# A change to a kernel

A Trainium2 kernel in Tile. Each change is traced through the code before it is run; then its result is given, and at the end why.

## The inputs

From the reference program:

~~~python
D_MODEL = 2048
BATCH = 1
SEQ = 256
DEPTH = 1
SB_HEADS = 8
SB_HEAD_DIM = 128
SB_WIDTH = SB_HEADS * SB_HEAD_DIM
SB_BLOCK = 128
SSD_D_INNER = 2048
SSD_HEAD_DIM = 64
SSD_HEADS = SSD_D_INNER // SSD_HEAD_DIM
SSD_GROUPS = 8
SSD_HEADS_PER_GROUP = SSD_HEADS // SSD_GROUPS
SSD_STATE = 128
SSD_CONV = 4
SSD_CHUNK = 256
SSD_CONV_CH = SSD_D_INNER + 2 * SSD_GROUPS * SSD_STATE
MEM_LEN = 256
MEM_HEADS = 4
MEM_HEAD_DIM = 256
MEM_WIDTH = MEM_HEADS * MEM_HEAD_DIM
N_BRANCHES = 3
NORM_EPS = 1e-6
IN_SPLITS = (SB_WIDTH, SB_WIDTH, SB_WIDTH, SB_WIDTH,
             SSD_D_INNER, SSD_CONV_CH, SSD_HEADS,
             MEM_WIDTH, MEM_WIDTH,
             N_BRANCHES * D_MODEL)
IN_WIDTH = sum(IN_SPLITS)
kernel_name = 'hybrid_stickbreak_ssd_memory_gated'
_drawn_inputs = setup_inputs
def setup_inputs(seed: int = 0) -> dict:
    key = jax.random.key(seed)
    ks = jax.random.split(key, 20)
    def dense(k, fan_in, fan_out):
        return jax.random.normal(k, (DEPTH, fan_in, fan_out), jnp.float32) * fan_in ** -0.5
    def gain(k, dim):
        return 1.0 + 0.02 * jax.random.normal(k, (DEPTH, dim), jnp.float32)
    dt0 = jnp.exp(jax.random.uniform(ks[8], (DEPTH, SSD_HEADS), jnp.float32,
                                     float(np.log(1e-3)), float(np.log(1e-1))))
    dt_bias = dt0 + jnp.log(-jnp.expm1(-dt0))
    a_log = jnp.log(jax.random.uniform(ks[9], (DEPTH, SSD_HEADS), jnp.float32, 1.0, 16.0))
    return {
        'x': jax.random.normal(ks[0], (BATCH, SEQ, D_MODEL), jnp.float32),
        'mem': jax.random.normal(ks[1], (BATCH, MEM_LEN, D_MODEL), jnp.float32),
        'norm_w': gain(ks[2], D_MODEL),
        'mem_norm_w': gain(ks[3], D_MODEL),
        'w_in': dense(ks[4], D_MODEL, IN_WIDTH),
        'b_gate': 0.01 * jax.random.normal(ks[5], (DEPTH, N_BRANCHES * D_MODEL), jnp.float32),
        'conv_w': jax.random.normal(ks[6], (DEPTH, SSD_CONV, SSD_CONV_CH), jnp.float32) * SSD_CONV ** -0.5,
        'conv_b': 0.01 * jax.random.normal(ks[7], (DEPTH, SSD_CONV_CH), jnp.float32),
        'dt_bias': dt_bias,
        'a_log': a_log,
        'd_skip': 1.0 + 0.1 * jax.random.normal(ks[10], (DEPTH, SSD_HEADS), jnp.float32),
        'ssd_norm_w': gain(ks[11], SSD_D_INNER),
        'w_mem_kv': dense(ks[12], D_MODEL, 2 * MEM_WIDTH),
        'w_branch_sb': dense(ks[13], SB_WIDTH, D_MODEL),
        'w_branch_ssd': dense(ks[14], SSD_D_INNER, D_MODEL),
        'w_branch_mem': dense(ks[15], MEM_WIDTH, D_MODEL),
        'w_out': dense(ks[16], D_MODEL, D_MODEL),
        'final_norm_w': 1.0 + 0.02 * jax.random.normal(ks[17], (D_MODEL,), jnp.float32),
    }
def setup_inputs(seed=0):
    import zlib
    import numpy as np
    out = dict(_drawn_inputs(seed))
    spreads = {}
    factors = {'norm_w': 3.555,
     'mem_norm_w': 8.0,
     'b_gate': 26.698,
     'conv_b': 58.076,
     'ssd_norm_w': 48.512,
     'final_norm_w': 8.01,
     'd_skip': 8.0}
    for name, (base, spread) in spreads.items():
        noise = np.random.default_rng([zlib.crc32(name.encode()), seed]).standard_normal(out[name].shape)
        drawn = base * np.exp(spread * noise) if base else spread * noise
        out[name] = __import__('jax').numpy.asarray(drawn.astype(out[name].dtype))
    for name, factor in factors.items():
        out[name] = (out[name] * factor).astype(out[name].dtype)
    return out
~~~

## The kernel

This version passes the check below. Lines that stand in the diff are not repeated here, as marked.

~~~python
import math
from collections import deque
from contextlib import ExitStack
import concourse.bass as bass
import concourse.tile as tile
from concourse import mybir
from concourse.masks import make_identity
from concourse._compat import with_exitstack
F32 = mybir.dt.float32
F32R = mybir.dt.float32r
AF = mybir.ActivationFunctionType
ALU = mybir.AluOpType
AX = mybir.AxisListType
P = 128
D = 2048
T = 256
NKT = D // P
GW = 512
KC = 2
EPS = 1e-6
RAWB = 4
NEG = -1.0e30
SB_HEADS = 8
MEM_HEADS = 4
SSD_GROUPS = 8
SSD_HEADS = 32
C_SBQ, C_SBK, C_SBV, C_SBZ = 0, 1024, 2048, 3072
C_SSDZ, C_XBC, C_DT = 4096, 6144, 10240
C_MEMQ, C_MEMZ, C_GATE = 10272, 11296, 12320
@with_exitstack
def trunk_kernel(
    ctx: ExitStack,
    tc: tile.TileContext,
    x, mem, norm_w, mem_norm_w, w_in, b_gate, conv_w, conv_b, dt_bias, a_log,
    d_skip, ssd_norm_w, w_mem_kv, w_branch_sb, w_branch_ssd, w_branch_mem,
    w_out, final_norm_w, out,
):
    nc = tc.nc
    const = ctx.enter_context(tc.tile_pool(name="const", bufs=1))
    big = ctx.enter_context(tc.tile_pool(name="big", bufs=16))
    stage = ctx.enter_context(tc.tile_pool(name="stage", bufs=3))
    tmp = ctx.enter_context(tc.tile_pool(name="tmp", bufs=2))
    sm = ctx.enter_context(tc.tile_pool(name="sm", bufs=4))
    dram = ctx.enter_context(tc.tile_pool(name="dram", bufs=1, space=bass.MemoryType.DRAM))
    psA = ctx.enter_context(tc.tile_pool(name="psA", bufs=4, space=bass.MemoryType.PSUM))
    psB = ctx.enter_context(tc.tile_pool(name="psB", bufs=4, space=bass.MemoryType.PSUM))
    cnt = [0]
    def nm(s):
        cnt[0] += 1
        return f"{s}_{cnt[0]}"
    def slot(shape, dt=F32, n="slot"):
        return big.tile(shape, dt, tag="slot", name=nm(n))
    def t4(shape, n="t4"):
        return tmp.tile(shape, F32, tag="t4", name=nm(n), bufs=3)
    def ta(shape, n):
        return tmp.tile(shape, F32, tag="ta", name=nm(n), bufs=3)
    def tb(shape, n):
        return tmp.tile(shape, F32, tag="tb", name=nm(n), bufs=4)
    def tq(shape, n):
        return tmp.tile(shape, F32, tag="tq", name=nm(n), bufs=2)
    def small(shape, n="small"):
        return sm.tile(shape, F32, tag="small", name=nm(n), bufs=12)
# ... lines 63 to 73 stand in the diff
    ones = const.tile([P, P], F32, name="ones")
# ... lines 75 to 87 stand in the diff
    lower = const.tile([P, P], F32, name="lower")
    nc.gpsimd.affine_select(out=lower, in_=ones, compare_op=ALU.is_ge, fill=0.0,
                            base=0, pattern=[[1, P]], channel_multiplier=-1)
    smask = const.tile([P, 3, P], F32, name="smask")
    nc.gpsimd.memset(smask, 0.0)
    for i in (0, 2):
        nc.gpsimd.affine_select(out=smask[:, i], in_=smask[:, 1], compare_op=ALU.is_gt,
                                fill=NEG, base=0, pattern=[[1, P]], channel_multiplier=-1)
    dmask = const.tile([P, P], F32, name="dmask")
    nc.gpsimd.affine_select(out=dmask, in_=smask[:, 1], compare_op=ALU.is_ge,
                            fill=NEG, base=0, pattern=[[1, P]], channel_multiplier=-1)
    hrow = const.tile([P, 3, SSD_HEADS], F32, name="hrow")
    for i, v in enumerate((dt_bias, a_log, d_skip)):
        nc.scalar.dma_start(hrow[:, i], v.partition_broadcast(P))
# ... lines 102 to 108 stand in the diff
        m = small([P, k], "ms")
        nc.gpsimd.tensor_scalar(m, ss, 1.0 / n, EPS, ALU.mult, ALU.add)
        nc.gpsimd.tensor_tensor(dst, m, mhalf[:, 0:k], ALU.pow)
    def split(hi, lo, src, scale=None):
        h32 = hi.bitcast(F32)
        if scale is None:
            nc.scalar.activation(hi, src, AF.Copy)
            nc.vector.tensor_tensor(lo, src, h32, ALU.subtract)
        else:
            nc.scalar.activation(hi, src, AF.Copy, scale=scale)
            nc.vector.scalar_tensor_tensor(lo, src, scale, h32, ALU.mult, ALU.subtract)
    class Cols:
        def __init__(self, nk, n):
            self.hi = [slot([P, 8, T], F32R, n + "h") for _ in range(nk // 8)]
# ... lines 123 to 184 stand in the diff
                nc.scalar.activation(dst[:, t, c0:c0 + GW], acc[t], AF.Copy,
                                     scale=scales[:, t:t + 1])
# ... lines 187 to 196 stand in the diff
        for j in range(2):
            for t in range(2):
                nc.tensor.transpose(ps[:, j, t * P:(t + 1) * P],
                                    rows[t][:, (k0 + j) * P:(k0 + j + 1) * P], ident)
# ... lines 201 to 215 stand in the diff
    xrows, xload = load_rows(x, "xrows")
    ss_m = const.tile([P, 2, 4], F32, name="ss_m")
    ss_x = const.tile([P, 2, 4], F32, name="ss_x")
# ... lines 219 to 260 stand in the diff
        for t in range(2):
            for d in range(2):
                nc.tensor.matmul(lg[:, t], qM[:, 2 * h + d, t * P:(t + 1) * P],
                                 kT[:, 2 * h + d], start=(d == 0), stop=(d == 1))
        yield
        mx = small([P, 2], "mx")
        nc.vector.tensor_reduce(mx, lg, AX.X, ALU.max)
        nmx = small([P, 2], "nmx")
# ... lines 269 to 279 stand in the diff
            for t in range(2):
                nc.tensor.transpose(pp[:, m, t * P:(t + 1) * P], pr[:, t, m * P:(m + 1) * P],
                                    ident)
        pT = tb([P, 2, T], "mpT")
# ... lines 284 to 329 stand in the diff
        nc.vector.tensor_tensor(z, r, r, ALU.mult)
        nc.vector.tensor_scalar(po, z, 2.0 / 19.0, 2.0 / 17.0, ALU.mult, ALU.add)
# ... lines 332 to 355 stand in the diff
        nc.tensor.matmul(lg[:, 0:256], kS[:, h, 0:P], qS[:, h], start=True, stop=True)
# ... lines 357 to 367 stand in the diff
        cu = bank([P, 3 * P], "scu")
        nc.tensor.matmul(cu[:, 0:128], upper, sp[:, 0:128], start=True, stop=True)
        nc.tensor.matmul(cu[:, 128:256], upper, sp[:, 128:256], start=True, stop=False)
        nc.tensor.matmul(cu[:, 128:256], ones, sp[:, 256:384], start=False, stop=True)
# ... lines 372 to 396 stand in the diff
            for t in range(2):
                nc.scalar.activation(zD[t][:, c0:c0 + GW], acc[t], AF.Copy,
                                     scale=rs_x[:, t:t + 1])
        return evac
# ... lines 401 to 443 stand in the diff
        xp = bank([P, 2, T], "xp")
        for b in range(2):
            i = 2 * g + b
            for t in range(2):
                nc.tensor.transpose(xp[:, t, b * P:(b + 1) * P],
                                    cT[i // 8][:, i % 8, t * P:(t + 1) * P], ident)
        acb = []
        for j in range(2):
            a = ta([P, 2, T], "acb")
            nc.sync.dma_start(a, acT[4 * g + 2 * j:4 * g + 2 * j + 2].partition_broadcast(P))
            acb.append(a)
        yield
        xn = tb([P, 2, T], "xn")
        nc.scalar.activation(xn, xp, AF.Copy)
        xs = tb([P, 2, T], "xs")
        xn4 = xn.rearrange("p t (h c) -> p t h c", c=64)
        for t in range(2):
            nc.gpsimd.tensor_tensor(xs.rearrange("p t (h c) -> p t h c", c=64)[:, t], xn4[:, t],
                                    dts[:, t, heads].unsqueeze(2).to_broadcast([P, 4, 64]),
                                    ALU.mult)
            nc.gpsimd.tensor_tensor(xn4[:, t], xn4[:, t],
                                    drow[:, heads].unsqueeze(2).to_broadcast([P, 4, 64]),
                                    ALU.mult)
        cb = bank([P, 3 * P], "cb")
        bT, cTT = cT[2], cT[3]
        nc.tensor.matmul(cb[:, 0:256], bT[:, g, 0:P], cTT[:, g], start=True, stop=True)
        nc.tensor.matmul(cb[:, 256:384], bT[:, g, P:T], cTT[:, g, P:T], start=True, stop=True)
        yield
        y = bank([P, 2, T], "y")
        for j in range(2):
            d = t4([P, 2, 3 * P], "dec")
            a = acb[j]
            am = tq([P, 2, T], "am")
            a4 = a.rearrange("p h (q t) -> p (h q) t", t=P)
            nc.gpsimd.tensor_tensor(am.rearrange("p h (q t) -> p (h q) t", t=P), a4,
                                    dmask.unsqueeze(1).to_broadcast([P, 4, P]), ALU.add)
            for e in range(2):
                hd = 4 * g + 2 * j + e
                n0, n1 = nac[:, 0, hd:hd + 1], nac[:, 1, hd:hd + 1]
                nc.scalar.activation(d[:, e, 0:P], am[:, e, 0:P], AF.Exp, bias=n0)
                nc.scalar.activation(d[:, e, P:T], a[:, e, P:T], AF.Exp, bias=n0)
                nc.scalar.activation(d[:, e, T:T + P], am[:, e, P:T], AF.Exp, bias=n1)
            nc.vector.tensor_tensor(d, d, cb.unsqueeze(1).to_broadcast([P, 2, 3 * P]), ALU.mult)
            yield
            for e in range(2):
                xc = slice((2 * j + e) * 64, (2 * j + e + 1) * 64)
                nc.tensor.matmul(y[:, 0, xc], d[:, e, 0:P], xs[:, 0, xc], start=True, stop=True)
                nc.tensor.matmul(y[:, 1, xc], d[:, e, P:T], xs[:, 0, xc], start=True, stop=False)
                nc.tensor.matmul(y[:, 1, xc], d[:, e, T:T + P], xs[:, 1, xc], start=False,
                                 stop=True)
            yield
        nc.vector.tensor_tensor(xn, y, xn, ALU.add)
        ss = small([P, 2], "gss")
        for t in range(2):
            nc.gpsimd.tensor_tensor(xn[:, t], xn[:, t], zD[t][:, cs], ALU.mult)
            nc.scalar.activation(xs[:, t], xn[:, t], AF.Square, accum_out=ss[:, t:t + 1])
        rs = small([P, 2], "grs")
        rsqrt_mean(rs, ss, T, 2)
# ... lines 502 to 527 stand in the diff
    def branch_evac(br, g, sig):
        cs = slice(g * GW, (g + 1) * GW)
        def evac(acc):
            for t in range(2):
                if br == 0:
                    nc.vector.tensor_tensor(merged[t][:, cs], acc[t], sig[:, t], ALU.mult)
                else:
                    nc.vector.tensor_tensor(sig[:, t], acc[t], sig[:, t], ALU.mult)
# ... lines 536 to 551 stand in the diff
        if br == 2:
# ... lines 553 to 570 stand in the diff
    ssy = const.tile([P, 2, 4], F32, name="ssy")
    def out_half(t, g, acc, xr):
        cs = slice(g * GW, (g + 1) * GW)
        nc.vector.tensor_tensor(yo[t][:, cs], acc, xr, ALU.add)
        junk = tq([P, GW], "junk")
        nc.scalar.activation(junk, yo[t][:, cs], AF.Square, accum_out=ssy[:, t, g:g + 1])
        if g < 3:
            nc.gpsimd.tensor_tensor(yo[t][:, cs], yo[t][:, cs], fw[:, cs], ALU.mult)
    def x_chunk(g):
        xr = t4([P, 2, GW], "xr")
        nc.scalar.dma_start(
            xr, x[:, g * GW:(g + 1) * GW].rearrange("(t p) n -> p t n", p=P))
        return xr
    def out_evac(g):
        xr = x_chunk(g)
        def evac(acc):
            for t in range(2):
                out_half(t, g, acc[t], xr[:, t])
        return evac
    for g in range(3):
        gemm(mT[0], NKT, w_out, g * GW, out_evac(g))
    g = 3
    xr = x_chunk(g)
    his, los = [], []
    for k0 in range(0, NKT, KC):
        if k0 % 4 == 0:
            his.append(slot([P, 4, GW], F32R, "wlh"))
            los.append(slot([P, 4, GW], F32R, "wll"))
        raw = load_chunk(w_out, g * GW, GW, k0, KC)
        split(his[-1][:, k0 % 4:k0 % 4 + KC], los[-1][:, k0 % 4:k0 % 4 + KC], raw)
    for t in range(2):
        acc = psA.tile([P, GW], F32, tag="acc", name=nm("acc"))
        tt = slice(t * P, (t + 1) * P)
        for kt in range(NKT):
            lh, ll = mT[0].at(kt)
            wh, wl = his[kt // 4][:, kt % 4], los[kt // 4][:, kt % 4]
            nc.tensor.matmul(acc, lh[:, tt], wh, start=(kt == 0), stop=False)
            nc.tensor.matmul(acc, lh[:, tt], wl, start=False, stop=False)
            nc.tensor.matmul(acc, ll[:, tt], wh, start=False, stop=(kt == NKT - 1))
        out_half(t, g, acc, xr[:, t])
        s1 = small([P, 1], "fs")
        nc.vector.tensor_reduce(s1, ssy[:, t], AX.X, ALU.add)
        rs = small([P, 1], "frs")
        rsqrt_mean(rs, s1, D, 1)
        for q in (3, 0, 1, 2):
            cs = slice(q * GW, (q + 1) * GW)
            if q == 3:
                nc.vector.scalar_tensor_tensor(yo[t][:, cs], yo[t][:, cs], rs, fw[:, cs],
                                               ALU.mult, ALU.mult)
            elif q == 1:
                nc.vector.tensor_scalar(yo[t][:, cs], yo[t][:, cs], rs, None, ALU.mult)
            else:
                nc.scalar.activation(yo[t][:, cs], yo[t][:, cs], AF.Copy, scale=rs)
            eng = nc.sync if q % 2 else nc.scalar
            eng.dma_start(out[t * P:(t + 1) * P, cs], yo[t][:, cs])
_INS = ['x', 'mem', 'norm_w', 'mem_norm_w', 'w_in', 'b_gate', 'conv_w', 'conv_b', 'dt_bias',
        'a_log', 'd_skip', 'ssd_norm_w', 'w_mem_kv', 'w_branch_sb', 'w_branch_ssd',
        'w_branch_mem', 'w_out', 'final_norm_w']
_OUT = ((T, D), 'float32')
def kernel(**inputs):
    import numpy as _np
    import concourse.bacc as _bacc
    from concourse.bass_utils import run_bass_kernel_spmd as _run
    nc = _bacc.Bacc("TRN2", target_bir_lowering=False, num_devices=1)
    arrays, args = {}, []
    for name in _INS:
        a = _np.ascontiguousarray(inputs[name])
        if name != 'final_norm_w':
            a = a.reshape(a.shape[1:])
        arrays[f"in_{name}_dram"] = a
        args.append(nc.dram_tensor(f"in_{name}_dram", a.shape, mybir.dt.from_np(a.dtype),
                                   kind="ExternalInput").ap())
    o = nc.dram_tensor("out_0_dram", _OUT[0], F32, kind="ExternalOutput").ap()
    with tile.TileContext(nc) as tc:
        trunk_kernel(tc, *args, o)
    r = _run(nc, [arrays], core_ids=[0])
    return r.results[0]["out_0_dram"].reshape(1, T, D)
~~~

## The check

Each version is built for the chip and then run in the instruction-level simulator with its race detector on. The run must end, and the outputs must be finite and agree with the reference within bounds. A version can fail by a data race, a semaphore race, a deadlock, NaN or inf, wrong values, a read of memory that it has not written, or a refusal by the build. The simulator fills memory that was never written with NaN and refuses most reads of bytes that still belong to an earlier tile. Tile gives a tile its slot at its first write; tiles of one tag take their slots in the order in which the code first writes them, while other ready work may be reordered; a deadlock over slots is found when the kernel is built.

## Change 1, to the kernel above

~~~diff
--- before.py
+++ after.py
@@ -63,11 +63,12 @@
     def bank(shape, n="bank"):
         return psB.tile(shape, F32, tag="bank", name=nm(n))
     vrows_a = tb([P, P], "vrows_a")
-    vrows_b = tb([80, P], "vrows_b")
-    nc.scalar.dma_start(vrows_b[0:16], mem_norm_w.rearrange("(r c) -> r c", c=P))
-    nc.scalar.dma_start(vrows_b[16:32], norm_w.rearrange("(r c) -> r c", c=P))
-    nc.scalar.dma_start(vrows_b[32:48], ssd_norm_w.rearrange("(r c) -> r c", c=P))
-    nc.scalar.dma_start(vrows_b[48:80], conv_b.rearrange("(r c) -> r c", c=P))
+    vrows_b = tb([64, P], "vrows_b")
+    vrows_m = tb([16, P], "vrows_m")
+    nc.scalar.dma_start(vrows_m, mem_norm_w.rearrange("(r c) -> r c", c=P))
+    nc.scalar.dma_start(vrows_b[0:16], norm_w.rearrange("(r c) -> r c", c=P))
+    nc.scalar.dma_start(vrows_b[16:32], ssd_norm_w.rearrange("(r c) -> r c", c=P))
+    nc.scalar.dma_start(vrows_b[32:64], conv_b.rearrange("(r c) -> r c", c=P))
     nc.scalar.dma_start(vrows_a, conv_w.rearrange("j (r c) -> (j r) c", c=P))
     ident = const.tile([P, P], F32, name="ident")
     make_identity(nc, ident)
@@ -75,13 +76,13 @@
     nc.gpsimd.memset(ones, 1.0)
     mhalf = const.tile([P, 8], F32, name="mhalf")
     nc.gpsimd.memset(mhalf, -0.5)
-    vecs = const.tile([P, 80], F32, name="vecs")
+    memw = const.tile([P, 16], F32, name="memw")
+    vecs = const.tile([P, 64], F32, name="vecs")
     convw = const.tile([P, 4, 32], F32, name="convw")
-    vp = bank([P, 512], "vp")
-    nc.tensor.transpose(vp[:, 0:80], vrows_b, ident[0:80, 0:80])
-    nc.vector.tensor_copy(vecs, vp[:, 0:80])
-    memw, normw = vecs[:, 0:16], vecs[:, 16:32]
-    ssdw, convb = vecs[:, 32:48], vecs[:, 48:80]
+    normw, ssdw, convb = vecs[:, 0:16], vecs[:, 16:32], vecs[:, 32:64]
+    vp = bank([P, 16], "vp")
+    nc.tensor.transpose(vp, vrows_m, ident[0:16, 0:16])
+    nc.vector.tensor_copy(memw, vp)
     upper = const.tile([P, P], F32, name="upper")
     nc.gpsimd.affine_select(out=upper, in_=ones, compare_op=ALU.is_gt, fill=0.0,
                             base=0, pattern=[[-1, P]], channel_multiplier=1)
@@ -102,7 +103,8 @@
     dtb, arow, drow = hrow[:, 0], hrow[:, 1], hrow[:, 2]
     rs_mem = const.tile([P, 2], F32, name="rs_mem")
     rs_x = const.tile([P, 2], F32, name="rs_x")
-    rs_q = const.tile([P, 2], F32, name="rs_q")
+    rbc_m = const.tile([P, T], F32, name="rbc_m")
+    rbc_x = const.tile([P, T], F32, name="rbc_x")
     dts = const.tile([P, 2, SSD_HEADS], F32, name="dts")
     nac = const.tile([P, 2, SSD_HEADS], F32, name="nac")
     def rsqrt_mean(dst, ss, n, k):
@@ -123,62 +125,77 @@
             self.lo = [slot([P, 8, T], F32R, n + "l") for _ in range(nk // 8)]
         def at(self, kt):
             return self.hi[kt // 8][:, kt % 8], self.lo[kt // 8][:, kt % 8]
-    background = deque()
-    def pump(n=1):
-        for _ in range(n):
-            if not background:
+    lanes = [deque(), deque()]
+    post = deque()
+    turn = [0]
+    def advance(lane):
+        while lane:
+            try:
+                next(lane[0])
                 return
-            g = background.popleft()
-            try:
-                next(g)
-                background.insert(min(1, len(background)), g)
             except StopIteration:
-                pass
+                lane.popleft()
+    def pump():
+        turn[0] += 1
+        if post:
+            post.popleft()()
+        advance(lanes[turn[0] % 2])
     def drain():
-        while background:
+        while lanes[0] or lanes[1] or post:
             pump()
     def load_chunk(w, c0, width, k0, kc):
         raw = stage.tile([P, kc, width], F32, tag="raw", name=nm("raw"), bufs=RAWB)
         nc.sync.dma_start(
             raw, w[k0 * P:(k0 + kc) * P, c0:c0 + width].rearrange("(k p) n -> p k n", p=P))
         return raw
-    def gemm(lhs, nk, w, c0, evac, width=GW, kc=KC, before=None, pumps=1):
+    def gemm(lhs, nk, w, c0, evac, cols=False, before=None, pumps=True):
         acc = [psA.tile([P, GW], F32, tag="acc", name=nm("acc")) for _ in range(2)]
-        for k0 in range(0, nk, kc):
+        for k0 in range(0, nk, KC):
             if before is not None:
                 before(k0)
-            raw = load_chunk(w, c0, width, k0, kc)
-            wh = stage.tile([P, kc, width], F32R, tag="wh", name=nm("wh"))
-            wl = stage.tile([P, kc, width], F32R, tag="wl", name=nm("wl"))
+            raw = load_chunk(w, c0, GW, k0, KC)
+            wh = stage.tile([P, KC, GW], F32R, tag="wh", name=nm("wh"))
+            wl = stage.tile([P, KC, GW], F32R, tag="wl", name=nm("wl"))
             split(wh, wl, raw)
-            for j in range(kc):
+            for j in range(KC):
                 kt = k0 + j
                 lh, ll = lhs.at(kt)
+                first, last = kt == 0, kt == nk - 1
+                if cols:
+                    for b in range(4):
+                        a = acc[b // 2][:, (b % 2) * T:(b % 2 + 1) * T]
+                        bs = slice(b * P, (b + 1) * P)
+                        nc.tensor.matmul(a, wh[:, j, bs], lh, start=first and b % 2 == 0,
+                                         stop=False, skip_group_check=True)
+                        nc.tensor.matmul(a, wh[:, j, bs], ll, start=False, stop=False,
+                                         skip_group_check=True)
+                        nc.tensor.matmul(a, wl[:, j, bs], lh, start=False, stop=last,
+                                         skip_group_check=True)
+                    continue
                 for t in range(2):
-                    a = acc[t][:, 0:width]
+                    a = acc[t]
                     tt = slice(t * P, (t + 1) * P)
-                    nc.tensor.matmul(a, lh[:, tt], wh[:, j], start=(kt == 0), stop=False)
+                    nc.tensor.matmul(a, lh[:, tt], wh[:, j], start=first, stop=False)
                     nc.tensor.matmul(a, lh[:, tt], wl[:, j], start=False, stop=False)
-                    nc.tensor.matmul(a, ll[:, tt], wh[:, j], start=False, stop=(kt == nk - 1))
-            pump(pumps)
+                    nc.tensor.matmul(a, ll[:, tt], wh[:, j], start=False, stop=last)
+            if pumps:
+                pump()
+        if cols:
+            acc = [a.rearrange("p (b t) -> p b t", t=T) for a in acc]
         evac(acc)
-    def natural(acc, scales):
-        n = t4([P, 2, GW], "nat")
-        for t in range(2):
-            nc.scalar.activation(n[:, t], acc[t], AF.Copy, scale=scales[:, t:t + 1])
-        return n
-    def to_cols(dst, b0, scales):
+    def to_cols(dst, b0, scale):
         def evac(acc):
-            n = natural(acc, scales)
             for pr in range(2):
-                ps = bank([P, 2, T], "tc")
-                for b in range(2):
-                    for t in range(2):
-                        blk = (2 * pr + b) * P
-                        nc.tensor.transpose(ps[:, b, t * P:(t + 1) * P],
-                                            n[:, t, blk:blk + P], ident)
-                nc.vector.tensor_copy(dst[:, b0 + 2 * pr:b0 + 2 * pr + 2], ps)
+                nc.vector.tensor_tensor(dst[:, b0 + 2 * pr:b0 + 2 * pr + 2], acc[pr],
+                                        scale.unsqueeze(1).to_broadcast([P, 2, T]), ALU.mult)
         return evac
+    def spread(dst, rs):
+        dg = tq([P, 2, P], "dg")
+        ps = bank([P, T], "rbc")
+        for t in range(2):
+            nc.vector.tensor_scalar(dg[:, t], ident, rs[:, t:t + 1], None, ALU.mult)
+            nc.tensor.matmul(ps[:, t * P:(t + 1) * P], ones, dg[:, t], start=True, stop=True)
+        nc.vector.tensor_copy(dst, ps)
     def to_rows(dst, c0, scales):
         def evac(acc):
             for t in range(2):
@@ -187,10 +204,9 @@
         return evac
     def load_rows(src, n):
         rows = [slot([P, D], F32, n) for _ in range(2)]
-        def part(q):
-            for t in range(2):
-                nc.sync.dma_start(rows[t][:, q * 512:(q + 1) * 512],
-                                  src[t * P:(t + 1) * P, q * 512:(q + 1) * 512])
+        def part(c0, c1):
+            for t in range(2):
+                nc.sync.dma_start(rows[t][:, c0:c1], src[t * P:(t + 1) * P, c0:c1])
         return rows, part
     def rows_to_cols(rows, dst, w, k0):
         ps = bank([P, 2, T], "xt")
@@ -201,15 +217,15 @@
         for j in range(2):
             hi, lo = dst.at(k0 + j)
             split(hi, lo, ps[:, j], scale=w[:, k0 + j:k0 + j + 1])
-    def row_scales(rows, dst, q, ss):
+    def row_squares(rows, ss, q):
         for t in range(2):
             junk = tq([P, 512], "junk")
             nc.scalar.activation(junk, rows[t][:, q * 512:(q + 1) * 512], AF.Square,
                                  accum_out=ss[:, t, q:q + 1])
-        if q == 3:
-            s1 = small([P, 2], "s1")
-            nc.vector.tensor_reduce(s1, ss, AX.X, ALU.add)
-            rsqrt_mean(dst, s1, D, 2)
+    def row_scales(dst, ss):
+        s1 = small([P, 2], "s1")
+        nc.vector.tensor_reduce(s1, ss, AX.X, ALU.add)
+        rsqrt_mean(dst, s1, D, 2)
     memT = Cols(NKT, "memT")
     hT = Cols(NKT, "hT")
     mrows, mload = load_rows(mem, "mrows")
@@ -219,42 +235,52 @@
     kT = slot([P, 8, T], F32, "kT")
     vM = slot([P, 2, 1024], F32, "vM")
     def before0(k0):
-        if k0 % 4 == 0:
-            mload(k0 // 4)
+        if k0 < 4:
+            mload(k0 * P, (k0 + 2) * P)
+        elif k0 % 4 == 0:
+            mload(k0 * P, (k0 + 4) * P)
         rows_to_cols(mrows, memT, memw, k0)
-        if k0 % 4 == 2:
-            row_scales(mrows, rs_mem, k0 // 4, ss_m)
+        if k0 >= 8:
+            row_squares(mrows, ss_m, (k0 - 8) // 2)
+        if k0 == 14:
+            row_scales(rs_mem, ss_m)
     def x_steps():
-        nc.tensor.transpose(vp[:, 80:208], vrows_a, ident)
-        nc.vector.tensor_copy(convw.rearrange("p a b -> p (a b)"), vp[:, 80:208])
-        for q in range(4):
-            xload(q)
+        ps = bank([P, P], "cwp")
+        nc.tensor.transpose(ps, vrows_a, ident)
+        nc.vector.tensor_copy(convw.rearrange("p a b -> p (a b)"), ps)
+        ps = bank([P, 64], "vecp")
+        nc.tensor.transpose(ps, vrows_b, ident[0:64, 0:64])
+        nc.vector.tensor_copy(vecs, ps)
+        spread(rbc_m, rs_mem)
         yield
         for k0 in range(0, NKT, 2):
             rows_to_cols(xrows, hT, normw, k0)
-            if k0 % 4 == 2:
-                row_scales(xrows, rs_x, k0 // 4, ss_x)
+            if k0 >= 8:
+                row_squares(xrows, ss_x, (k0 - 8) // 2)
             yield
-        nc.vector.tensor_scalar(rs_q, rs_x, SB_SCALE, None, ALU.mult)
-    SB_SCALE = 128.0 ** -0.5
-    gemm(memT, NKT, w_mem_kv, 0, to_cols(kT, 0, rs_mem), before=before0, pumps=0)
-    background.append(x_steps())
-    gemm(memT, NKT, w_mem_kv, 512, to_cols(kT, 4, rs_mem))
+        row_scales(rs_x, ss_x)
+        spread(rbc_x, rs_x)
+    gemm(memT, NKT, w_mem_kv, 1024, to_rows(vM, 0, rs_mem), before=before0, pumps=False)
+    for q in range(4):
+        xload(q * 512, (q + 1) * 512)
+    lanes[0].append(x_steps())
+    gemm(memT, NKT, w_mem_kv, 1024 + GW, to_rows(vM, GW, rs_mem))
     for g in range(2):
-        gemm(memT, NKT, w_mem_kv, 1024 + g * GW, to_rows(vM, g * GW, rs_mem))
+        gemm(memT, NKT, w_mem_kv, g * GW, to_cols(kT, 4 * g, rbc_m), cols=True)
     drain()
+    wdt = tb([P, NKT, SSD_HEADS], "wdt")
+    nc.sync.dma_start(wdt, w_in[:, C_DT:C_DT + SSD_HEADS].rearrange("(k p) n -> p k n", p=P))
     qM = slot([P, 8, T], F32, "qM")
-    zM = slot([P, 2, 1024], F32, "zM")
-    for g in range(2):
-        gemm(hT, NKT, w_in, C_MEMQ + g * GW, to_cols(qM, 4 * g, rs_x))
-    for g in range(2):
-        gemm(hT, NKT, w_in, C_MEMZ + g * GW, to_rows(zM, g * GW, rs_x))
-    zS = slot([P, 2, 1024], F32, "zS")
-    for g in range(2):
-        gemm(hT, NKT, w_in, C_SBZ + g * GW, to_rows(zS, g * GW, rs_x))
+    zM = slot([P, 8, T], F32, "zM")
+    zS = slot([P, 8, T], F32, "zS")
+    for dst, c0 in ((qM, C_MEMQ), (zM, C_MEMZ), (zS, C_SBZ)):
+        for g in range(2):
+            gemm(hT, NKT, w_in, c0 + g * GW, to_cols(dst, 4 * g, rbc_x), cols=True)
     for z in (zM, zS):
-        for t in range(2):
-            nc.scalar.activation(z[:, t], z[:, t], AF.Silu)
+        for q in range(2):
+            ins = nc.scalar.activation(z[:, 4 * q:4 * q + 4], z[:, 4 * q:4 * q + 4], AF.Silu)
+    with tc.issue_after(ins.ins):
+        explog = nc.scalar.preload_act_table_set("natural_log_exp_and_others")
     oM = Cols(8, "oM")
     def mem_head(h):
         lg = bank([P, 2, T], "mlg")
@@ -269,11 +295,14 @@
         nc.vector.tensor_scalar(nmx, mx, -1.0 / 16.0, None, ALU.mult)
         pr = ta([P, 2, T], "mpr")
         sums = small([P, 2], "sums")
-        for t in range(2):
-            nc.scalar.activation(pr[:, t], lg[:, t], AF.Exp, bias=nmx[:, t:t + 1],
-                                 scale=1.0 / 16.0, accum_out=sums[:, t:t + 1])
+        with tc.issue_after(explog.ins):
+            for t in range(2):
+                nc.scalar.activation(pr[:, t], lg[:, t], AF.Exp, bias=nmx[:, t:t + 1],
+                                     scale=1.0 / 16.0, accum_out=sums[:, t:t + 1])
         rec = small([P, 2], "rec")
         nc.vector.reciprocal(rec, sums)
+        for t in range(2):
+            nc.vector.tensor_scalar(pr[:, t], pr[:, t], rec[:, t:t + 1], None, ALU.mult)
         yield
         pp = bank([P, 2, T], "mpp")
         for m in range(2):
@@ -284,46 +313,39 @@
         nc.vector.tensor_copy(pT, pp)
         yield
         po = bank([P, 2, T], "mpo")
-        for t in range(2):
+        for d in range(2):
             for m in range(2):
-                nc.tensor.matmul(po[:, t], pT[:, m, t * P:(t + 1) * P],
-                                 vM[:, m, h * T:(h + 1) * T], start=(m == 0), stop=(m == 1))
+                c = h * T + d * P
+                nc.tensor.matmul(po[:, d], vM[:, m, c:c + P], pT[:, m],
+                                 start=(m == 0), stop=(m == 1))
         yield
         o = tq([P, 2, T], "mo")
-        for t in range(2):
-            nc.vector.scalar_tensor_tensor(o[:, t], po[:, t], rec[:, t:t + 1],
-                                           zM[:, t, h * T:(h + 1) * T], ALU.mult, ALU.mult)
-        yield
-        ot = bank([P, 2, T], "mot")
-        for b in range(2):
-            for t in range(2):
-                nc.tensor.transpose(ot[:, b, t * P:(t + 1) * P], o[:, t, b * P:(b + 1) * P],
-                                    ident)
-        split(oM.hi[0][:, 2 * h:2 * h + 2], oM.lo[0][:, 2 * h:2 * h + 2], ot)
-        yield
-    for h in range(MEM_HEADS):
-        background.append(mem_head(h))
-    qS = slot([P, 8, T], F32, "qS")
-    kS = slot([P, 8, T], F32, "kS")
-    vS = slot([P, 2, 1024], F32, "vS")
-    for g in range(2):
-        gemm(hT, NKT, w_in, C_SBQ + g * GW, to_cols(qS, 4 * g, rs_q))
-    for g in range(2):
-        gemm(hT, NKT, w_in, C_SBK + g * GW, to_cols(kS, 4 * g, rs_x))
-    for g in range(2):
-        gemm(hT, NKT, w_in, C_SBV + g * GW, to_rows(vS, g * GW, rs_x))
-    drain()
+        nc.vector.tensor_tensor(o, po, zM[:, 2 * h:2 * h + 2], ALU.mult)
+        split(oM.hi[0][:, 2 * h:2 * h + 2], oM.lo[0][:, 2 * h:2 * h + 2], o)
+        yield
     acT = dram.tile([SSD_HEADS, T], F32, name="acT")
-    def dt_evac(acc):
-        w = t4([P, 7, 2, SSD_HEADS], "dtw")
+    def dt_steps():
+        acc = bank([P, 2, SSD_HEADS], "dtp")
+        for k0 in range(0, NKT, 2):
+            for kt in (k0, k0 + 1):
+                for t in range(2):
+                    for i, part in enumerate(hT.at(kt)):
+                        nc.tensor.matmul(acc[:, t], part[:, t * P:(t + 1) * P].bitcast(F32),
+                                         wdt[:, kt], start=(kt + t + i == 0),
+                                         stop=(kt == NKT - 1 and i == 1),
+                                         skip_group_check=True)
+            yield
+        w = t4([P, 8, 2, SSD_HEADS], "dtw")
         xv, ab, den, r, z, po, adt = (w[:, i] for i in range(7))
         for t in range(2):
-            nc.vector.scalar_tensor_tensor(xv[:, t], acc[t][:, 0:32], rs_x[:, t:t + 1], dtb,
+            nc.vector.scalar_tensor_tensor(xv[:, t], acc[:, t], rs_x[:, t:t + 1], dtb,
                                            ALU.mult, ALU.add)
+        av = w[:, 7, 0]
         nc.scalar.activation(ab, xv, AF.Abs)
-        nc.scalar.activation(ab, ab, AF.Exp, scale=-1.0)
-        av = small([P, SSD_HEADS], "av")
-        nc.scalar.activation(av, arow, AF.Exp)
+        with tc.issue_after(explog.ins):
+            nc.scalar.activation(ab, ab, AF.Exp, scale=-1.0)
+            nc.scalar.activation(av, arow, AF.Exp)
+        yield
         nc.vector.tensor_scalar(den, ab, 2.0, None, ALU.add)
         nc.vector.reciprocal(r, den)
         nc.vector.tensor_tensor(r, r, ab, ALU.mult)
@@ -332,24 +354,42 @@
         for k in range(15, 0, -2):
             nc.vector.tensor_tensor(po, po, z, ALU.mult)
             nc.vector.tensor_scalar(po, po, 2.0 / k, None, ALU.add)
+            if k % 4 == 3:
+                yield
         nc.vector.tensor_tensor(po, po, r, ALU.mult)
         nc.vector.scalar_tensor_tensor(dts.rearrange("p a b -> p (a b)"),
                                        xv.rearrange("p a b -> p (a b)"), 0.0,
                                        po.rearrange("p a b -> p (a b)"), ALU.max, ALU.add)
         nc.vector.tensor_tensor(adt, dts, av.unsqueeze(1).to_broadcast([P, 2, SSD_HEADS]),
                                 ALU.mult)
+        yield
         ps = bank([P, 512], "acps")
         nc.tensor.matmul(ps[:, 0:32], lower, adt[:, 0], start=True, stop=True)
         nc.tensor.matmul(ps[:, 32:64], ones, adt[:, 0], start=True, stop=False)
         nc.tensor.matmul(ps[:, 32:64], lower, adt[:, 1], start=False, stop=True)
         nc.vector.tensor_copy(nac.rearrange("p a b -> p (a b)"), ps[:, 0:64])
+        yield
         pt = bank([SSD_HEADS, T], "act")
         for t in range(2):
             nc.tensor.transpose(pt[:, t * P:(t + 1) * P], nac[:, t], ident)
         at = tq([SSD_HEADS, T], "at")
         nc.vector.tensor_scalar(at, pt, -1.0, None, ALU.mult)
         nc.scalar.dma_start(acT, at)
+        yield
+    lanes[0].append(dt_steps())
+    for h in range(MEM_HEADS):
+        lanes[1 - h % 2].append(mem_head(h))
+    qS = slot([P, 8, T], F32, "qS")
+    kS = slot([P, 8, T], F32, "kS")
+    vS = slot([P, 2, 1024], F32, "vS")
+    for g in range(2):
+        gemm(hT, NKT, w_in, C_SBQ + g * GW, to_cols(qS, 4 * g, rbc_x), cols=True)
+    for g in range(2):
+        gemm(hT, NKT, w_in, C_SBK + g * GW, to_cols(kS, 4 * g, rbc_x), cols=True)
+    for g in range(2):
+        gemm(hT, NKT, w_in, C_SBV + g * GW, to_rows(vS, g * GW, rs_x))
     oS = Cols(8, "oS")
+    sb_last = []
     def sb_head(h):
         hs = slice(h * P, (h + 1) * P)
         lg = bank([P, 3 * P], "slg")
@@ -357,11 +397,13 @@
         nc.tensor.matmul(lg[:, 256:384], kS[:, h, P:T], qS[:, h, P:T], start=True, stop=True)
         yield
         lm = ta([P, 3 * P], "lm")
-        nc.vector.tensor_tensor(lm, lg, smask.rearrange("p a b -> p (a b)"), ALU.add)
+        nc.vector.scalar_tensor_tensor(lm, lg, 128.0 ** -0.5,
+                                       smask.rearrange("p a b -> p (a b)"), ALU.mult, ALU.add)
         sp = tb([P, 3 * P], "sp")
         nc.scalar.activation(sp, lm, AF.Abs)
-        nc.scalar.activation(sp, sp, AF.Exp, scale=-1.0)
-        nc.scalar.activation(sp, sp, AF.Ln, bias=ones[:, 0:1])
+        with tc.issue_after(explog.ins):
+            nc.scalar.activation(sp, sp, AF.Exp, scale=-1.0)
+            nc.scalar.activation(sp, sp, AF.Ln, bias=ones[:, 0:1])
         nc.vector.scalar_tensor_tensor(sp, lm, 0.0, sp, ALU.max, ALU.add)
         nc.gpsimd.tensor_tensor(lm, lm, sp, ALU.subtract)
         yield
@@ -372,25 +414,21 @@
         nc.tensor.matmul(cu[:, 256:384], upper, sp[:, 256:384], start=True, stop=True)
         yield
         nc.vector.tensor_tensor(lm, lm, cu, ALU.subtract)
-        nc.scalar.activation(lm, lm, AF.Exp)
-        yield
-        po = bank([P, 2, P], "spo")
-        nc.tensor.matmul(po[:, 0], lm[:, 0:128], vS[:, 0, hs], start=True, stop=True)
-        nc.tensor.matmul(po[:, 1], lm[:, 128:256], vS[:, 0, hs], start=True, stop=False)
-        nc.tensor.matmul(po[:, 1], lm[:, 256:384], vS[:, 1, hs], start=False, stop=True)
-        yield
-        o = tq([P, 2, P], "so")
-        nc.vector.tensor_tensor(o, po, zS[:, :, hs], ALU.mult)
-        yield
-        ot = bank([P, T], "sot")
-        for t in range(2):
-            nc.tensor.transpose(ot[:, t * P:(t + 1) * P], o[:, t], ident)
-        split(oS.hi[0][:, h], oS.lo[0][:, h], ot)
-        yield
-    nc.scalar.preload_act_table_set("natural_log_exp_and_others")
-    gemm(hT, NKT, w_in, C_DT, dt_evac, width=SSD_HEADS, kc=NKT)
+        with tc.issue_after(explog.ins):
+            sb_last.append(nc.scalar.activation(lm, lm, AF.Exp))
+        yield
+        po = bank([P, T], "spo")
+        nc.tensor.matmul(po, vS[:, 0, hs], lm[:, 0:256], start=True, stop=False,
+                         skip_group_check=True)
+        nc.tensor.matmul(po[:, P:T], vS[:, 1, hs], lm[:, 256:384], start=False, stop=True,
+                         skip_group_check=True)
+        yield
+        o = tq([P, T], "so")
+        nc.vector.tensor_tensor(o, po, zS[:, h], ALU.mult)
+        split(oS.hi[0][:, h], oS.lo[0][:, h], o)
+        yield
     for h in range(SB_HEADS):
-        background.append(sb_head(h))
+        lanes[h % 2].append(sb_head(h))
     zD = [slot([P, D], F32, "zD") for _ in range(2)]
     def z_evac(c0):
         def evac(acc):
@@ -401,43 +439,40 @@
     for g in range(4):
         gemm(hT, NKT, w_in, C_SSDZ + g * GW, z_evac(g * GW))
     cT = [slot([P, 8, T], F32, "cT") for _ in range(4)]
-    def conv_steps(n, g, pr):
-        ps = bank([P, 2, T], "cv")
-        for b in range(2):
-            for t in range(2):
-                blk = (2 * pr + b) * P
-                nc.tensor.transpose(ps[:, b, t * P:(t + 1) * P], n[:, t, blk:blk + P], ident)
-        for b in range(2):
-            i = 4 * g + 2 * pr + b
-            u = ps[:, b]
-            a = cT[i // 8][:, i % 8]
-            nc.scalar.activation(a, u, AF.Identity, bias=convb[:, i:i + 1],
-                                 scale=convw[:, 3, i:i + 1])
-            for s in range(1, 4):
-                nc.vector.scalar_tensor_tensor(a[:, s:T], u[:, 0:T - s],
-                                               convw[:, 3 - s, i:i + 1], a[:, s:T],
-                                               ALU.mult, ALU.add)
     def conv_evac(g):
         def evac(acc):
-            n = natural(acc, rs_x)
             for pr in range(2):
-                conv_steps(n, g, pr)
+                u2 = tq([P, 2, T], "cu")
+                nc.vector.tensor_tensor(u2, acc[pr], rbc_x.unsqueeze(1).to_broadcast([P, 2, T]),
+                                        ALU.mult)
+                post.append(lambda pr=pr, u2=u2: taps(u2, g, pr))
+        def taps(u2, g, pr):
+            for b in range(2):
+                i = 4 * g + 2 * pr + b
+                u = u2[:, b]
+                a = cT[i // 8][:, i % 8]
+                nc.scalar.activation(a, u, AF.Identity, bias=convb[:, i:i + 1],
+                                     scale=convw[:, 3, i:i + 1])
+                for s in range(1, 4):
+                    nc.vector.scalar_tensor_tensor(a[:, s:T], u[:, 0:T - s],
+                                                   convw[:, 3 - s, i:i + 1], a[:, s:T],
+                                                   ALU.mult, ALU.add)
         return evac
+    def silu(a):
+        while len(sb_last) < SB_HEADS:
+            yield
+        with tc.issue_after(sb_last[-1].ins):
+            nc.scalar.activation(a, a, AF.Silu)
+        yield
+    for i, g in enumerate((4, 5, 6, 7, 0, 1, 2, 3)):
+        gemm(hT, NKT, w_in, C_XBC + g * GW, conv_evac(g), cols=True)
+        if i < 4:
+            lanes[i % 2].append(silu(zD[i // 2][:, (i % 2) * 1024:(i % 2 + 1) * 1024]))
+    while post:
+        pump()
     for g in (4, 5, 6, 7, 0, 1, 2, 3):
-        gemm(hT, NKT, w_in, C_XBC + g * GW, conv_evac(g))
-    drain()
+        lanes[g % 2].append(silu(cT[g // 2][:, 4 * (g % 2):4 * (g % 2) + 4]))
     oD = []
-    def silu_steps():
-        for z in zD:
-            for q in range(2):
-                nc.scalar.activation(z[:, q * 1024:(q + 1) * 1024],
-                                     z[:, q * 1024:(q + 1) * 1024], AF.Silu)
-                yield
-        for c in (2, 3, 0, 1):
-            for q in range(2):
-                nc.scalar.activation(cT[c][:, 4 * q:4 * q + 4], cT[c][:, 4 * q:4 * q + 4],
-                                     AF.Silu)
-                yield
     def ssd_group(g):
         heads = slice(4 * g, 4 * g + 4)
         cs = slice(g * T, (g + 1) * T)
@@ -502,26 +537,37 @@
         for t in range(2):
             nc.scalar.activation(zD[t][:, cs], xn[:, t], AF.Copy, scale=rs[:, t:t + 1])
         yield
-    def ssd_cols():
-        for g in range(SSD_GROUPS):
-            ot = bank([P, 2, T], "dot")
-            for b in range(2):
-                c = (2 * g + b) * P
-                for t in range(2):
-                    nc.tensor.transpose(ot[:, b, t * P:(t + 1) * P], zD[t][:, c:c + P], ident)
-            for b in range(2):
-                hi, lo = oD[0].at(2 * g + b)
-                split(hi, lo, ot[:, b], scale=ssdw[:, 2 * g + b:2 * g + b + 1])
-            yield
-    background.append(silu_steps())
+    def ssd_cols(g):
+        if not oD:
+            oD.append(Cols(NKT, "oD"))
+        ot = bank([P, 2, T], "dot")
+        for b in range(2):
+            c = (2 * g + b) * P
+            for t in range(2):
+                nc.tensor.transpose(ot[:, b, t * P:(t + 1) * P], zD[t][:, c:c + P], ident)
+        for b in range(2):
+            hi, lo = oD[0].at(2 * g + b)
+            split(hi, lo, ot[:, b], scale=ssdw[:, 2 * g + b:2 * g + b + 1])
+        yield
+    for i in range(SSD_GROUPS):
+        lanes[i % 2].append(ssd_group(i))
+    for i in range(SSD_GROUPS):
+        lanes[i % 2].append(ssd_cols(i))
     merged = [slot([P, D], F32, "merged") for _ in range(2)]
     mT = []
+    def merged_cols(k0):
+        ps = bank([P, 2, T], "mt")
+        for j in range(2):
+            for t in range(2):
+                nc.tensor.transpose(ps[:, j, t * P:(t + 1) * P],
+                                    merged[t][:, (k0 + j) * P:(k0 + j + 1) * P], ident)
+        split(mT[0].hi[k0 // 8][:, k0 % 8:k0 % 8 + 2], mT[0].lo[k0 // 8][:, k0 % 8:k0 % 8 + 2],
+              ps)
     def gate_evac(c0, sig):
-        gb = tmp.tile([P, GW], F32, tag="gb", name=nm("gb"), bufs=1)
-        nc.scalar.dma_start(gb, b_gate[c0:c0 + GW].partition_broadcast(P))
+        nc.scalar.dma_start(sig[:, 0], b_gate[c0:c0 + GW].partition_broadcast(P))
         def evac(acc):
-            for t in range(2):
-                nc.vector.scalar_tensor_tensor(sig[:, t], acc[t], rs_x[:, t:t + 1], gb,
+            for t in (1, 0):
+                nc.vector.scalar_tensor_tensor(sig[:, t], acc[t], rs_x[:, t:t + 1], sig[:, 0],
                                                ALU.mult, ALU.add)
             nc.scalar.activation(sig, sig, AF.Sigmoid)
         return evac
@@ -536,16 +582,9 @@
                     nc.gpsimd.tensor_tensor(merged[t][:, cs], merged[t][:, cs], sig[:, t],
                                             ALU.add)
             if br == 2:
+                post.append(lambda: None)
                 for pr in range(2):
-                    ps = bank([P, 2, T], "mt")
-                    k0 = 4 * g + 2 * pr
-                    for j in range(2):
-                        for t in range(2):
-                            nc.tensor.transpose(ps[:, j, t * P:(t + 1) * P],
-                                                merged[t][:, (k0 + j) * P:(k0 + j + 1) * P],
-                                                ident)
-                    split(mT[0].hi[k0 // 8][:, k0 % 8:k0 % 8 + 2],
-                          mT[0].lo[k0 // 8][:, k0 % 8:k0 % 8 + 2], ps)
+                    post.append(lambda pr=pr: merged_cols(4 * g + 2 * pr))
         return evac
     branches = ((4096, oM, 8, w_branch_mem), (0, oS, 8, w_branch_sb), (2048, None, 16, w_branch_ssd))
     for br, (g0, src, nk, wb) in enumerate(branches):
@@ -553,18 +592,10 @@
             drain()
             mT.append(Cols(NKT, "mT"))
             src = oD[0]
-        if br == 1:
-            drain()
-            oD.append(Cols(NKT, "oD"))
-            background.append(ssd_cols())
         for g in range(4):
             sig = t4([P, 2, GW], "sig")
             gemm(hT, NKT, w_in, C_GATE + g0 + g * GW, gate_evac(g0 + g * GW, sig))
             gemm(src, nk, wb, g * GW, branch_evac(br, g, sig))
-            if br == 0 and g == 0:
-                drain()
-                for i in range(SSD_GROUPS):
-                    background.append(ssd_group(i))
     yo = [slot([P, D], F32, "yo") for _ in range(2)]
     fw = slot([P, D], F32, "fw")
     nc.scalar.dma_start(fw, final_norm_w.partition_broadcast(P))
~~~

### Trace

1. Hunks in order.
 - Setup: `vrows_b` becomes [64, P] plus `vrows_m` [16, P] (tag tb, 4 slots). `memw` and `vecs` are separate. `rbc_m`/`rbc_x` [P, T] replace `rs_q`.
 - Scheduling: two `lanes` plus `post` replace `background`.
 - `gemm` gains `cols`, `to_cols` multiplies by a broadcast row, and `spread` builds that row.
 - Row loads and squares are regrouped, and the vM gemms come before kT.
 - `wdt` (tb) and `dt_steps` replace the narrow gemm.
 - zM, zS and both head outputs are held by channel. `issue_after` edges appear.
 - Conv uses `u2` (tq, 2 slots) and deferred taps.
 - SSD groups and `ssd_cols` sit in lanes. `sig[:, 0]` holds the gate bias; `merged_cols` is deferred.

2. Vectors. 2048/128 = 16 rows each for norm_w and ssd_norm_w, 32 for conv_b: rows 0:16, 16:32, 32:64. `normw, ssdw, convb` use the same bounds. Is `vecs` read before it is written? `normw` is first read in the second step of `x_steps`, and `tensor_copy(vecs, ps)` is in the first. `memw` is copied at setup, before `before0`. Closed.

3. Memory rows. `mload` covers columns 0-256 at k0=0, 256-512 at 2, 512-1024 at 4, 1024-1536 at 8 and 1536-2048 at 12. `rows_to_cols` at k0=6 reads 768-1024, already loaded. Squares q=0..3 run at k0=8,10,12,14; q=2 at 12 reads 1024-1536, and q=3 at 14 reads the load of 12. `rs_mem` is written at 14, before the first `to_rows` evac.

4. `x_steps`. Three pumping gemms give 24 pumps; the first has turn=1, so lane 0 advances on even turns, 12 times. The generator needs 10: setup with `spread(rbc_m, rs_mem)`, eight column pairs, then `row_scales` and `spread(rbc_x, rs_x)`. `rbc_m` is traced at pump 2; the first kT evac follows pump 16. hT is complete at pump 18, and its first gemm follows the drain.

5. `spread`. `ones.T @ diag(rs[:, t])` puts rs[c, t] in column t*128+c of every partition, matching token order. The second `start=True` clears only bits, and the first block is already finished. Values are right.

6. `cols` accumulation. Output [128 channels, 256 tokens] = `wh[:, j, bs]`.T @ `lh`. Two blocks share one 2 KiB bank. At kt=0, b=0 has start and b=1 does not: does b=1 add to stale data? The Trainium skill's PSUM page says `first_mm` clears the whole bank over the written quadrants, and a later matmul overwrites where the bit is clear. b=0 covers all 128 partitions, so b=1's first matmul overwrites and its next two add. At kt=7 all add, and at kt=15 `stop=last`. No second start clears b=0. `acc[pr]` [P, 2, T] matches its destination, and the multiply has only one PSUM input.

7. `dt_steps`. `wdt` is 16*32*4 = 2048 bytes, the tb size. The only start is kt=t=i=0; t=1 finds clear bits in columns 32-63. Both operands are F32 after the bitcast, and hi plus lo restores h. `w` has 8 planes; `av = w[:, 7, 0]` is beyond the seven named. The bank stays held over eight yields, leaving three for a lane 1 head that holds about one.

8. Head outputs. In `mem_head`, `pr` is normalised before its transpose, then `vM[:, m, c:c+P]`.T @ `pT[:, m]` gives channels h*256+d*128, block 2h+d of `zM`. In `sb_head`, `lm[:, 0:256]` is key block 0 by all queries, and `lm[:, 256:384]` is block 1 by queries 128-255, added to `po[:, P:T]`, whose bits the first matmul set. The 128**-0.5 removed with `rs_q` is now in the `lm` instruction, before the mask.

9. Big slots, 16. Could zD's first write wait on memory heads traced later? Lane 0 holds 16 dt steps and two heads of 5, so 26; lane 1 holds 10. The q, k, v gemms give 48 pumps, 24 per lane, leaving 2 steps in lane 0. These finish by the fourth pump of the first zD gemm, while zD is written after eight. Live then: hT 4, oM 2, zS, qS, kS, vS = 10, plus zD 2 = 12, later oS 2 = 14. cT[2] makes 15.

10. cT[3] and onward. Each lane has 24 stickbreak steps. After 32 zD pumps lane 0 has 10 left and lane 1 has 8, finished by conv pump 20. cT[3] starts near pump 25, with four slots free. cT[0] and cT[1] fit. All four cT plus hT, oM, oS, zD make 14; merged makes 16, exactly full.

11. oD. `ssd_cols` is not traced ahead of the groups that release cT. Each lane has 4 silu, 28 group and 4 column steps. oD first appears at a lane's advance 33, when the other lane has made at least 32. Every group is then traced, cT can be released, and oD fits. Both br 0 and br 1 give 48 pumps, and br 2 drains.

12. Cross-lane reads. Group 1 in lane 1 needs silu g=0, 4, 6 from lane 0. Both lanes are empty when the cT silus are appended, and strict alternation gives lane 0 four advances before lane 1's fifth. `ssd_cols(g)` is in the lane of group g, behind it. The zD silus wait for `len(sb_last)` to reach 8, reached in conv; all four end before the cT silus.

13. Small tags. `u2` fills both tq slots, and the next pump runs a tap before the lane, so `so` can take the first slot. Two groups want four `acb` in three ta slots; is that a cycle? The fourth write waits for group 0's j=0 reads, which need only dec, am, cb and a tile already written, so they can be scheduled first. t4 holds one `sig` and two `dec`, three at most. Two groups hold xn and xs in four tb slots, and cb and y in four banks; xp is read before cb is written, so none is exceeded.

14. Gate bias. `for t in (1, 0)` consumes `sig[:, 0]` for t=1 before overwriting it for t=0. Correct order.

15. Late `merged_cols`. After g=3 of br 2, three posts remain. The first output gemm pumps after k0=0 (empty), 2 (columns 12-13) and 4 (14-15). Block 12 is read at k0=12. Blocks 8-11 were pumped in g=3's gate gemm.

16. `issue_after` edges all point to earlier-traced ACT instructions: zS silu, `explog`, last stickbreak exp. None points forward. `explog.ins` relies on the preload returning an instruction; no printed line shows it. Space: two rows of 1 KiB are added, the 2 KiB `gb` goes.

17. No fault was found. The riskiest new access is the output gemm reading mT while its last four blocks are still queued in `post`; `pump()` inside that gemm writes them before k0=12. Remaining doubt lies with the slot-full merged write and the preload's return value. The forecast is a pass.

Verdict before the run: it passes the check (chance of passing: 83 in 100).

### Result

The version passed the check.

## Why change 1 passed

A near version read memory that it had not written, or went out of bounds:

~~~text
RuntimeError: Attempt to read data for sbuf tensor rs_mem_121 (id: 20) accessed memory that's uninitialized
~~~

From that version to this one:

~~~diff
--- before.py
+++ after.py
@@ -243,4 +243,6 @@
         if k0 >= 8:
             row_squares(mrows, ss_m, (k0 - 8) // 2)
+        if k0 == 14:
+            row_scales(rs_mem, ss_m)
     def x_steps():
         ps = bank([P, P], "cwp")
@@ -260,5 +262,4 @@
         spread(rbc_x, rs_x)
     gemm(memT, NKT, w_mem_kv, 1024, to_rows(vM, 0, rs_mem), before=before0, pumps=False)
-    row_scales(rs_mem, ss_m)
     for q in range(4):
         xload(q * 512, (q + 1) * 512)
~~~

The easiest place to break was `rs_mem`. The first gemm is now `to_rows(vM, 0, rs_mem)`, whose evac reads `scales[:, t:t + 1]`, and `gemm` calls `evac(acc)` as its last statement. The writer must therefore be issued before that evac.

`before0` does so. At `k0 == 14`, `row_squares(mrows, ss_m, (k0 - 8) // 2)` fills the last column, q = 3, and `row_scales(rs_mem, ss_m)` reduces all four. `gemm` calls `before(k0)` in each trip, ahead of the evac. That call runs with `pumps=False`, so no lane work comes between.

The near version put `row_scales(rs_mem, ss_m)` after the gemm call. Its evac then read `rs_mem` with no earlier writer, and the message names that tensor, `rs_mem_121`, as uninitialized. Tile's dependencies follow the order in which the code issues accesses, so a later write cannot supply an earlier read. The rule comes from the code's order; the message confirms the unwritten read.

The other deferred write holds too: three posts remain at the first output gemm and are popped after k0 = 0, 2 and 4, so mT blocks 12 to 15 are written before the trip at k0 = 12 reads them.

On a chip. No chip run of this version is shown, and a pass in the simulator leaves that open.

The trace in hindsight. The forecast was right. Step 3 decided the near version's place: `rs_mem` "is written at 14, before the first `to_rows` evac". The last step ranked the mT read as riskiest instead; that access holds by its own count.

Step 10 is false in "four slots free". At cT[3]'s first write, hT 4, oM 2, oS 2, zD 2 and cT[2] make 11 of 16, leaving five; its conclusion stands.

The result settles step 16's open point that `explog.ins` rests on the preload's return value, and the full-slot merged write of step 10. Step 13 names the wrong group for `acb`: 218 pumps precede the branch gemms, so lane 1 advances first, group 1 writes its two tiles before group 0, and the fourth write waits for group 1's j=0 reads. Its conclusion stands. Its scheduling order for `acb` was partly a guess about Tile; the build found no slot deadlock.

To carry over. When a gemm whose evac uses a scale is moved to the front, check that the scale's writer is issued before that gemm's `evac(acc)` inside the call, not merely next to the call, and that its last partial sum precedes it.
